# A change to a kernel

A Trainium2 kernel in raw Bass. Each change is traced through the code before it is run; then its result is given, and at the end why.

## The inputs

From the reference program:

~~~python
D_MODEL = 1024
BATCH = 1
SEQ = 256
DEPTH = 2
CHUNK = 64
Q_BLOCK = 128
EPS = 1e-6
FOX_HEAD_DIM = 64
FOX_WIDTH = D_MODEL // 4
FOX_HEADS = FOX_WIDTH // FOX_HEAD_DIM
HGRN_KEY_DIM = 128
HGRN_WIDTH = D_MODEL // 2
HGRN_HEADS = HGRN_WIDTH // 128
HGRN_VAL_DIM = HGRN_WIDTH // HGRN_HEADS
HGRN_FORGET_DIM = HGRN_HEADS * HGRN_KEY_DIM
S5_WIDTH = D_MODEL // 4
S5_GROUP = 16
S5_GROUPS = S5_WIDTH // S5_GROUP
S5_STATE = 64
MIX_WIDTH = FOX_WIDTH + HGRN_WIDTH + S5_WIDTH
D_FF = 2816
IN_SIZES = [FOX_WIDTH, FOX_WIDTH, FOX_WIDTH, FOX_HEADS,
            HGRN_FORGET_DIM, HGRN_FORGET_DIM, HGRN_WIDTH, HGRN_WIDTH,
            S5_WIDTH]
IN_WIDTH = sum(IN_SIZES)
IN_SPLITS = [int(v) for v in np.cumsum(IN_SIZES)[:-1]]
kernel_name = "hybrid_fox_hgrn2_s5_macaron"
~~~

The reference program's inputs, by name, type and shape:

~~~text
x: float32 [1, 256, 1024]
ffn1_norm: float32 [2, 1024]
ffn1_w_gate: float32 [2, 1024, 2816]
ffn1_w_up: float32 [2, 1024, 2816]
ffn1_w_down: float32 [2, 2816, 1024]
mix_norm: float32 [2, 1024]
w_in: float32 [2, 1024, 3076]
fox_f_bias: float32 [2, 4]
fox_q_gain: float32 [2, 64]
fox_k_gain: float32 [2, 64]
hgrn_lb: float32 [2, 512]
hgrn_o_gain: float32 [2, 512]
s5_lambda_re: float32 [2, 16, 64]
s5_lambda_im: float32 [2, 16, 64]
s5_log_step: float32 [2, 16]
s5_B_re: float32 [2, 16, 64, 16]
s5_B_im: float32 [2, 16, 64, 16]
s5_C_re: float32 [2, 16, 16, 64]
s5_C_im: float32 [2, 16, 16, 64]
s5_D: float32 [2, 256]
s5_glu_w: float32 [2, 256, 256]
s5_glu_b: float32 [2, 256]
w_out: float32 [2, 1024, 1024]
ffn2_norm: float32 [2, 1024]
ffn2_w_gate: float32 [2, 1024, 2816]
ffn2_w_up: float32 [2, 1024, 2816]
ffn2_w_down: float32 [2, 2816, 1024]
~~~

## The kernel

This version passes the check below. Parts that the changes do not touch are left out, as marked.

~~~python
from contextlib import ExitStack
import numpy as np
import concourse.bass as bass
from concourse import mybir
F32 = mybir.dt.float32
F32R = mybir.dt.float32r
U8 = mybir.dt.uint8
ALU = mybir.AluOpType
ACT = mybir.ActivationFunctionType
AX = mybir.AxisListType
P = 128
DEPTH = 2
T = 256
D = 1024
KT = D // P
FF = 2816
ITERS = FF // 256
FOX_HEADS, FOX_DIM = 4, 64
HEADS = 4
GROUPS, GROUP, STATE = 16, 16, 64
S5_TILES = GROUPS * STATE // P
CHUNK = 64
LAG = 4
NC = T // LAG
EPS = 1e-6
FFN_UNITS = 3 * ITERS
IN_UNITS = 12
OUT_UNITS = 4
UNITS = 2 * FFN_UNITS + IN_UNITS + OUT_UNITS
SPLIT_UNITS = 2 * FFN_UNITS
RING = 3
AHEAD = 2
VISITS = UNITS // RING
COLS = {}
_at = 0
for _name, _n in [("gain_mix", KT), ("gain_ffn2", KT), ("gain_next", KT), ("lam_re", S5_TILES),
                  ("lam_im", S5_TILES), ("log_step", S5_TILES), ("lb_logit", 2 * HEADS), ("later_layer", 1),
                  ("o_gain", HEADS), ("skip", 2), ("glu_b", 2), ("q_gain", 1), ("k_gain", 1), ("f_bias", 1),
                  ("w_forget", KT * FOX_HEADS), ("b_re", 2 * P), ("b_im", 2 * P),
                  ("c_re", S5_TILES * 32), ("c_im", S5_TILES * 32), ("glu_w", 512),
                  ("row_re", 2 * P), ("row_im", 2 * P), ("row_step", 2 * P), ("bt_re", S5_TILES * 32),
                  ("bt_im", S5_TILES * 32)]:
    COLS[_name] = (_at, _n)
    _at += _n
NPAR = _at
LEVELS = [1, 2, 4, 8, 16, 32, 64]
NLEV = len(LEVELS)
NSTEP = NLEV + 2
TWO_PI = 2.0 * np.pi
PI_A = 6.28125
PI_B = float(np.float32(np.round((TWO_PI - PI_A) * 2.0 ** 22) / 2.0 ** 22))
PI_C = float(np.float32(TWO_PI - PI_A - PI_B))
ROUND = 1.5 * 2.0 ** 23
SCALARS = [-2.0, 1.0, 0.0]
class Steps:
    def __init__(self, engine, sem, layer, per_layer):
        self.engine, self.sem, self.base, self.per_layer, self.n = engine, sem, layer * per_layer, per_layer, 0
    def mark(self, instruction):
        self.n += 1
        return instruction.then_inc(self.sem, 1)
    def wait(self):
        if self.n:
            self.engine.wait_ge(self.sem, self.base + self.n)
    def close(self):
        assert self.n == self.per_layer, f"{self.n} steps in a layer, not {self.per_layer}"
DVE_STEPS = 67
POOL_STEPS = 70
def build(nc, xT, stream, params, gain0, consts, masks, out):
    ctx = ExitStack()
    with ctx:
        def sb(name, shape, dt=F32, where=ctx):
            return where.enter_context(nc.sbuf_tensor(name, shape, dt))
        def sem(name):
            return ctx.enter_context(nc.semaphore(name))
# ... lines 75 to 80 left out
        rstd = sb("rstd", [P, T])
# ... lines 82 to 92 left out
        rows = sb("rows", [P, 8, 2 * P])
# ... lines 94 to 119 left out
        key = sb("key", [P, HEADS, T])
# ... lines 121 to 124 left out
        attn = sb("attn", [P, 2 * HEADS, P])
        attn_x = sb("attn_x", [P, HEADS, P])
        v_b = sb("v_b", [P, 2, 512])
        osq = orms[:, 0, :, :].rearrange("p h t -> p (h t)")
        orn = orms[:, 1, :, :].rearrange("p h t -> p (h t)")
        u = sb("u", [P, 2, T])
        s5a = rows[:, 0:4, :].rearrange("p a (j c) -> p (a j) c", j=4).rearrange("p (j a) c -> p j a c", a=2)
        s5b = rows[:, 4:8, :].rearrange("p a (j c) -> p (a j) c", j=4).rearrange("p (j a) c -> p j a c", a=2)
        xs = sb("xs", [P, S5_TILES, 2, NC + 1])
        y = trig_tmp[:, 0:4, :].rearrange("p (a b) t -> p a (b t)", a=2)
        z = trig_tmp[:, 4:8, :].rearrange("p (a b) t -> p a (b t)", a=2)
        bg = sb("bg", [P, HEADS, T])
        fqk = sb("fqk", [P, 2, 2, T])
        fsq = sb("fsq", [P, 2, 2 * T])
        fv = sb("fv", [P, 2, 256])
        fl = sb("fl", [4, 4, T])
        fox_out = fsq[:, 0, :].rearrange("p (a t) -> p a t", a=2)
        s5_out = cos[:, :, :].rearrange("p (m j) c -> p m (j c)", m=2)
        sc = sb("sc", [P, FOX_HEADS, 384])
        raw.append(rows[:, :, :].rearrange("p a t -> p (a t)"))
        pT = w_lag[:, :, :, :].rearrange("p a b c -> p (a b c)")
        fst = sb("fst", [P, 4, 8])
        ps = ctx.enter_context(nc.psum_tensor("ps", [P, 8 * 512], F32))
        def bank(b, n=1):
            return ps[:, b * 512:(b + n) * 512]
        def out_bank(n):
            return bank((n + 2) % 4)
        ident = con[:, 0:P]
        def head_row(hd, n):
            return ident[0:4, hd:hd + 1].broadcast_to([4, n])
        ones = con[:, P:2 * P]
        halves = con[:, 2 * P:3 * P]
        cmask = con[:, 3 * P:3 * P + 384]
        carry = con[:, 3 * P + 384:3 * P + 384 + T]
        def scalar(value, shape):
            at = 3 * P + 384 + T + SCALARS.index(value)
            col = con[:, at:at + 1]
            for _ in shape[2:]:
                col = col.unsqueeze(1)
            return col.broadcast_to(shape)
        def prm(name, a=0, n=None):
            at, size = COLS[name]
            return par[:, at + a:at + (size if n is None else a + n)]
        hgrn_out = ring[:, :, :, :].rearrange("p (h j) a c -> p h (j a c)", h=HEADS)
        raw_loaded = [sem(f"raw_loaded{s}") for s in range(4)]
# ... lines 170 to 231 left out
        af_ln = sem("af_ln")
        cum_ready = sem("cum_ready")
# ... lines 234 to 256 left out
            def load(n, slot):
                sp.dma_start(raw[slot][:, :], stream[bass.ds(n, 1), :, :].rearrange("o p c -> p (o c)")
                             ).then_inc(raw_loaded[slot], 16)
            def load_split(n, at, slot):
                sp.wait_ge(hi_written, n + 1)
                sp.wait_ge(lo_written, n + 1)
                load(at, slot)
# ... lines 264 to 297 left out
        def _(pool):
# ... lines 299 to 305 left out
            pool.dma_start(trig_tmp[:, 0:NLEV, :], masks).then_inc(consts_loaded, 16)
            def sum_squares(norm, first=False):
                for m in range(1, KT):
                    pool.wait_ge(sq_ready, norm * KT + m + 1)
                    if m == 1:
                        if not first:
                            pool.wait_ge(sums_done, norm)
                        a = sq[:, 0, :]
                    else:
                        pool.wait_ge(sumsq_added, norm * 7 + m - 1)
                        a = sumsq[:, :]
                    pool.tensor_tensor(sumsq[:, :], a, sq[:, m % 4, :], ALU.add).then_inc(sumsq_added, 1)
            sum_squares(0, first=True)
            with pool.Fori(0, DEPTH) as l:
# ... lines 320 to 324 left out
                def squared(r):
                    pc, psn = rot[:, r, 0, :], rot[:, r, 1, :]
                    qc, qs = rot[:, 1 - r, 0, :], rot[:, 1 - r, 1, :]
                    t1 = s5s[:, 11, :]
                    steps.wait()
                    steps.mark(pool.tensor_tensor(qc, pc, pc, ALU.mult))
                    pool.tensor_tensor(t1, psn, psn, ALU.mult)
                    steps.mark(pool.tensor_tensor(qs, pc, psn, ALU.mult))
                    steps.wait()
                    steps.mark(pool.tensor_tensor(qc, qc, t1, ALU.subtract))
                    steps.mark(pool.tensor_tensor(qs, qs, qs, ALU.add))
# ... lines 336 to 422 left out
        def _(e):
            def square(norm, m, first=False):
                if not first or m >= 4:
                    e.wait_ge(sumsq_added, norm * 7 + (m - 4 if m > 5 else 1 if m >= 4 else 0))
                e.activation(sq[:, m % 4, :], x[:, m, :], ACT.Square).then_inc(sq_ready, 1)
            def boundary(norm, hi_at, wait_x, gain):
                for m in range(KT):
                    wait_x(m)
                    if hi_at is None:
                        e.activation(h[:, m, :], x[:, m, :], ACT.Copy, scale=gain[:, m:m + 1]
                                     ).then_inc(h_ready, 1)
                    else:
                        e.activation(xg_hi[:, m, :], x[:, m, :], ACT.Copy, scale=gain[:, m:m + 1]
                                     ).then_inc(xg_hi_ready, 1)
                    square(norm, m)
            def split_hi(n, visit, slot):
                e.wait_ge(raw_loaded[slot], (visit + 1) * 16)
                e.wait_ge(units_done, n + 1)
                e.activation(hi[slot][:, :], raw[slot][:, :], ACT.Copy).then_inc(hi_written, 1)
            def ffn_start(n0, v0, norm, rstd_step):
                split_hi(n0 + 2, v0, 2)
                e.wait_ge(sums_done, norm + 1)
                e.activation(ln_ms[:, :], bank(7)[:, 0:T], ACT.Ln, scale=1.0 / D, bias=eps[:, :]
                             ).then_inc(rstd_steps, 1)
                e.wait_ge(rstd_steps, rstd_step)
                e.activation(rstd[:, :], ln_ms[:, :], ACT.Exp, scale=-0.5).then_inc(rstd_ready, 1)
                split_hi(n0 + 3, v0 + 1, 0)
            def ffn_steps(f, n0, v0, ahead, between=lambda: None, later=lambda: None):
                def gated(i, odd, after_silu=lambda: None, first=False):
                    e.wait_ge(gate_scaled, f * ITERS + i + 1)
                    e.activation(silu[:, :, :], gate[:, :, :], ACT.Silu).then_inc(silu_done, 1)
                    after_silu()
                    e.wait_ge(act_ready, f * ITERS + i + 1)
                    if not first:
                        e.wait_ge(units_done, n0 + i * 3 - 1 + RING)
                    e.activation(act_hi[odd][:, :, :], act[:, :, :], ACT.Copy).then_inc(act_hi_ready, 1)
                def split_three(i, first=False):
                    if not first:
                        split_hi(n0 + i * 3 + 5, v0 + i + 1, 2)
                    split_hi(n0 + i * 3 + 6, v0 + i + 2, 0)
                    split_hi(n0 + i * 3 + 7, v0 + i + 2, 1)
# ... lines 464 to 491 left out
            with e.Fori(0, DEPTH) as l:
# ... lines 493 to 496 left out
                def parameters():
                    e.wait_ge(par_loaded, l * 16 + 16)
                    e.activation(rows[:, 7, :], prm("row_step"), ACT.Exp)
                    e.activation(s5s[:, 0, :], prm("log_step"), ACT.Exp).then_inc(s5_dt, 1)
                    e.wait_ge(s5_args, l * 2 + 1)
                    e.activation(mag[:, :], s5s[:, 1, :], ACT.Exp).then_inc(s5_funs, 1)
                    e.activation(lbs[:, 2:4, :], lbs[:, 0:2, :], ACT.Exp).then_inc(s5_funs, 1)
                    e.wait_ge(s5_args, l * 2 + 2)
                    e.activation(s5s[:, 4, :], s5s[:, 3, :], ACT.Sin).then_inc(s5_funs, 1)
                    e.activation(s5s[:, 5, :], s5s[:, 3, :], ACT.Sin, scale=0.5).then_inc(s5_funs, 1)
                def row_functions():
                    e.wait_ge(row_args, l + 1)
                    e.activation(rows[:, 0, :], rows[:, 0, :], ACT.Exp).then_inc(row_funs, 1)
                    e.activation(rows[:, 2, :], rows[:, 1, :], ACT.Sin).then_inc(row_funs, 1)
                    e.activation(rows[:, 3, :], rows[:, 1, :], ACT.Sin, scale=0.5).then_inc(row_funs, 1)
                ffn_steps(l * 2, l * SPLIT_UNITS, l * VISITS, False, parameters, row_functions)
                def wait_x1(m):
                    e.wait_ge(x_ready, l * 24 + m + 1)
                boundary(l * 3 + 1, None, wait_x1, prm("gain_mix"))
                e.wait_ge(sums_done, l * 3 + 2)
                e.activation(ln_ms[:, :], bank(7)[:, 0:T], ACT.Ln, scale=1.0 / D, bias=eps[:, :]).then_inc(rstd_steps, 1)
                e.activation(rstd_tok[:, 2:4], bank(7)[:, T:T + 2], ACT.Ln, scale=1.0 / D, bias=eps[:, :]
                             ).then_inc(rstd_steps, 1)
# ... lines 520 to 522 left out
                e.activation(lag_out[:, :], bank(6)[:, 0:192], ACT.Copy).then_inc(lag_ready, 1)
                e.activation(rstd[:, :], ln_ms[:, :], ACT.Exp, scale=-0.5).then_inc(rstd_ready, 1)
                e.wait_ge(proj_dve, l * 9 + 3)
                e.activation(key[:, :, :], bf[:, :, :], ACT.Sigmoid).then_inc(bf_sig, 1)
                def values(n, dst):
                    e.wait_ge(rstd_ready, l * 3 + 2)
                    e.wait_ge(in_used, l * IN_UNITS + n + 1)
                    for t in range(2):
                        e.activation(dst(t), bank(4 + n % 2)[:, t * 256:(t + 1) * 256], ACT.Copy,
                                     scale=rstd_tok[:, t:t + 1]).then_inc(proj_act, 1)
                def fox_norm(w):
                    e.wait_ge(proj_dve, l * 9 + 6 + w)
                    e.activation(fsq[:, w, :], fqk[:, w, :, :].rearrange("p a t -> p (a t)"), ACT.Square
                                 ).then_inc(fsq_ready, 1)
                def fox_rms():
                    for w in range(2):
                        e.wait_ge(fsum_done, l * 2 + w + 1)
                        e.activation(fsq[:, w, :], bank(6 + w), ACT.Ln, scale=1.0 / FOX_DIM, bias=eps[:, :]
                                     ).then_inc(fln, 1)
                    for w in range(2):
                        e.wait_ge(fln, l * 2 + w + 1)
                        e.activation(fsq[:, w, :], fsq[:, w, :], ACT.Exp, scale=-0.5).then_inc(frn_ready, 1)
                def fox_exp(t):
                    e.wait_ge(max_ready, l * 2 + 2 - t)
                    for hd in range(FOX_HEADS):
                        part = sc[:, hd, 0:P] if t == 0 else sc[:, hd, P:384]
                        e.activation(part, part, ACT.Exp, bias=fst[:, 1, t * 4 + hd:t * 4 + hd + 1],
                                     accum_out=fst[:, 2, t * 4 + hd:t * 4 + hd + 1]).then_inc(exp_done, 1)
                pT_heads = pT.rearrange("p (h c) -> p h c", c=384)
                e.wait_ge(y_ready, l + 1)
                e.activation(z, y, ACT.Gelu_apprx_tanh).then_inc(z_ready, 1)
                e.wait_ge(glu_done, l + 1)
                for m in range(2):
                    last = e.activation(y[:, m, :], bank(7)[:, m * T:(m + 1) * T], ACT.Sigmoid,
                                        bias=prm("glu_b", m, 1))
                last.then_inc(sg_ready, 1)
                fox_norm(0)
                fox_norm(1)
                e.wait_ge(af_abs, l + 1)
                e.activation(fl[:, 1, :], fl[:, 1, :], ACT.Exp, scale=-1.0).then_inc(af_exp, 1)
                e.wait_ge(af_exp, l + 1)
                e.activation(fl[:, 1, :], fl[:, 1, :], ACT.Ln, bias=ones[0:4, 0:1]).then_inc(af_ln, 1)
                values(7, lambda t: v_b[:, t, 0:256])
                fox_rms()
                values(8, lambda t: v_b[:, t, 256:512])
                fox_exp(1)
                values(9, lambda t: fv[:, t, :])
                fox_exp(0)
                e.wait_ge(pt_done, l * 2 + 1)
                e.activation(pT_heads[:, 0:2, P:384], bank(6).rearrange("p (h c) -> p h c", c=T), ACT.Copy
                             ).then_inc(pt_act, 1)
                e.wait_ge(o_done, l + 1)
                e.activation(osq[:, :], bank(0, 2), ACT.Square).then_inc(osq_ready, 1)
                e.wait_ge(pt_done, l * 2 + 2)
                e.activation(pT_heads[:, :, 0:P], bank(6).rearrange("p (h c) -> p h c", c=P), ACT.Copy
                             ).then_inc(pt_act, 1)
                e.wait_ge(osum_done, l + 1)
                e.activation(orn[:, :], bank(2, 2), ACT.Ln, scale=1.0 / P, bias=eps[:, :]).then_inc(oln, 1)
                e.wait_ge(oln, l + 1)
                e.activation(osq[:, :], orn[:, :], ACT.Exp, scale=-0.5).then_inc(orn_ready, 1)
# ... lines 583 to 588 left out
                def wait_x2(m):
                    e.wait_ge(x_ready, l * 24 + 8 + m + 1)
                boundary(l * 3 + 2, l * 2 + 1, wait_x2, prm("gain_ffn2"))
                ffn_start(l * SPLIT_UNITS + FFN_UNITS, l * VISITS + 16, l * 3 + 2, l * 4 + 4)
                ffn_steps(l * 2 + 1, l * SPLIT_UNITS + FFN_UNITS, l * VISITS + 16, True)
                def wait_x3(m):
                    e.wait_ge(x_ready, l * 24 + 16 + m + 1)
                boundary(l * 3 + 3, l * 2 + 2, wait_x3, prm("gain_next"))
        @block.tensor
        def _(pe):
            def three(acc, w_hi, w_lo, a_hi, a_lo, start, stop):
                pe.matmul(acc, w_hi, a_hi, start=start, stop=False, skip_group_check=True)
                pe.matmul(acc, w_hi, a_lo, start=False, stop=False, skip_group_check=True)
                return pe.matmul(acc, w_lo, a_hi, start=False, stop=stop, skip_group_check=True)
            def down_acc(m):
                return bank(m // 2)[:, (m % 2) * T:(m % 2 + 1) * T]
            def row_sums(norm, tokens):
                pe.wait_ge(consts_loaded, 32)
                pe.wait_ge(sumsq_added, norm * 7 + 7)
                last = pe.matmul(bank(7)[:, 0:T], ones, sumsq[:, :], start=True, stop=True)
                if tokens:
                    for t in range(2):
                        last = pe.matmul(bank(7)[:, T + t:T + t + 1], sumsq[:, t * P:(t + 1) * P], ones[:, 0:1],
                                         start=True, stop=True, skip_group_check=True)
                last.then_inc(sums_done, 1)
# ... lines 614 to 629 left out
                def gate_up(half, n, slot, b, first):
                    pe.wait_ge(lo_written, n + 1 + RING)
                    for m in range(2):
                        for k in range(KT):
                            w = k * 256 + m * P
                            last = three(bank(b + m)[:, half * T:(half + 1) * T], hi[slot][:, w:w + P],
                                         lo[slot][:, w:w + P], xg_hi[:, k, :], xg_lo[:, k, :],
                                         k == 0, k == KT - 1)
                    last.then_inc(units_done, 1)
# ... lines 639 to 667 left out
            with pe.Fori(0, DEPTH) as l:
                ffn(l * 2, l * SPLIT_UNITS, l * 3)
                dve_units = [0, 1, 2, 3, 4, 5, 6, 10, 11]
                def unit_loaded(n):
                    pe.wait_ge(raw_loaded[n % RING], (l * VISITS + ITERS + n // RING + 1) * 16)
                def unit_ready(n):
                    if n - 2 in dve_units:
                        pe.wait_ge(proj_dve, l * 9 + dve_units.index(n - 2) + 1)
                    elif n >= 2:
                        pe.wait_ge(proj_act, l * 6 + (n - 2 - 7) * 2 + 2)
                def project(n, at_tile={}):
                    unit_ready(n)
                    unit_loaded(n)
                    b = bank(4 + n % 2)
                    for k in range(KT):
                        if k in at_tile:
                            at_tile[k]()
                        if n == 0:
                            pe.wait_ge(h_ready, l * KT + k + 1)
                        for m in range(2):
                            last = pe.matmul(b[:, m * T:(m + 1) * T],
                                             raw[n % RING][:, k * 256 + m * P:k * 256 + m * P + P], h[:, k, :],
                                             start=k == 0 and m == 0, stop=k == KT - 1, skip_group_check=True)
                    last.then_inc(in_used, 1)
                def project_tokens(n, at_tile={}):
                    unit_ready(n)
                    unit_loaded(n)
                    b = bank(4 + n % 2)
                    for k in range(KT):
                        if k in at_tile:
                            at_tile[k]()
                        for t in range(2):
                            last = pe.matmul(b[:, t * 256:(t + 1) * 256], h[:, k, t * P:(t + 1) * P],
                                             raw[n % RING][:, k * 256:(k + 1) * 256],
                                             start=k == 0 and t == 0, stop=k == KT - 1, skip_group_check=True)
                    last.then_inc(in_used, 1)
# ... lines 704 to 719 left out
                def lag_matrix():
                    pe.wait_ge(tables_ready, l * 2 + 2)
                    for h in range(2):
                        for part, name in enumerate(("bt_re", "bt_im")):
                            for q in range(4):
                                jj = q * 2 + h
                                last = pe.matmul(bank(6)[32 * q:32 * q + 32, h * 96:(h + 1) * 96],
                                                 prm(name, jj * 32, 32), c_out[:, part, jj, 0:3, :],
                                                 start=h == 0 and part == 0, stop=part == 1, skip_group_check=True)
                    last.then_inc(lag_done, 1)
                def level(n):
                    b = bank(2 * (n % 2), 2)
                    pe.wait_ge(kq_ready, l * (NSTEP - 1) + max(n, 1))
                    if n == 0:
                        pe.wait_ge(bu_read, l + 1)
                    if n >= 2:
                        pe.wait_ge(lev_read, l * NSTEP + n - 1)
                    for hd in range(HEADS):
                        if n == NSTEP - 1:
                            last = pe.matmul(b[:, hd * P:(hd + 1) * P], key[:, hd, 0:P], qd[:, hd, P:T],
                                             start=True, stop=True, skip_group_check=True)
                            continue
                        for t in range(2):
                            i = hd * 2 + t
                            tok = slice(t * P, (t + 1) * P)
                            if n == 0:
                                last = pe.matmul(b[:, i * P:(i + 1) * P], key[:, hd, tok], bq[:, hd, tok],
                                                 start=True, stop=True, skip_group_check=True)
                            else:
                                c = qd[:, hd, tok].rearrange("p (n s k) -> p n s k", s=2, k=LEVELS[n - 1])
                                last = pe.matmul(b[:, i * P // 2:(i + 1) * P // 2], key[:, hd, tok], c[:, :, 1, :],
                                                 start=True, stop=True, skip_group_check=True)
                    last.then_inc(lev_done, 1)
                def fox_sums(w):
                    pe.wait_ge(fsq_ready, l * 2 + w + 1)
                    if w == 0:
                        pe.wait_ge(y_ready, l + 1)
                    pe.matmul(bank(6 + w), halves, fsq[:, w, :], start=True, stop=True).then_inc(fsum_done, 1)
# ... lines 758 to 778 left out
                def s5_glu():
                    pe.wait_ge(z_ready, l + 1)
                    for m in range(2):
                        for k in range(2):
                            last = pe.matmul(bank(7)[:, m * T:(m + 1) * T], prm("glu_w", k * T + m * P, P),
                                             z[:, k, :], start=k == 0, stop=k == 1, skip_group_check=True)
                    last.then_inc(glu_done, 1)
                def fox_scores(t, first):
                    n, tok = (t + 1) * P, slice(t * P, (t + 1) * P)
                    dst = lambda hd: bank(6 + hd % 2)[:, hd // 2 * n:(hd // 2 + 1) * n]
                    def products(pair):
                        if pair == 0 and t == 1:
                            pe.wait_ge(fqk_ready, l * 2 + 2)
                            pe.wait_ge(cum_ready, l + 1)
                            pe.wait_ge(frn_ready, l * 2 + 2)
                        elif pair == 0:
                            pe.wait_ge(sc_read, l * 2 + 1)
                        for hd in (2 * pair, 2 * pair + 1):
                            r = 64 * (hd % 2)
                            pe.matmul(dst(hd), fqk[r:r + 64, 0, pair, tok], fqk[r:r + 64, 1, pair, 0:n],
                                      start=True, stop=False, skip_group_check=True)
                    def sums(hd):
                        pe.matmul(dst(hd), fl[:, 2, tok], head_row(hd, n), start=False, stop=False,
                                  skip_group_check=True)
                        last = pe.matmul(dst(hd), head_row(hd, P), fl[:, 3, 0:n], start=False, stop=True,
                                         skip_group_check=True)
                        if hd == FOX_HEADS - 1:
                            last.then_inc(sc_done, 1)
                    steps = [lambda: products(0), lambda: sums(0), lambda: sums(1), lambda: products(1),
                             lambda: sums(2), lambda: sums(3)]
                    return {first + i: step for i, step in enumerate(steps)}
                def fox_transposes(t):
                    if t == 1:
                        pe.wait_ge(p_ready, l * 2 + 1)
                        pe.wait_ge(sc_read, l * 2 + 2)
                    else:
                        pe.wait_ge(p_ready, l * 2 + 2)
                        pe.wait_ge(pt_act, l * 2 + 1)
                    i = 0
                    for hd in range(FOX_HEADS):
                        for part in ((1, 2) if t == 1 else (0,)):
                            last = pe.transpose(ps[:, 6 * 512 + i * P:6 * 512 + (i + 1) * P],
                                                sc[:, hd, part * P:(part + 1) * P], ident)
                            i += 1
                    last.then_inc(pt_done, 1)
# ... lines 824 to 838 left out
                def hgrn_output():
                    pe.wait_ge(lev_read, l * NSTEP + NSTEP)
                    pe.wait_ge(proj_act, l * 6 + 4)
                    for hd in range(HEADS):
# ... lines 843 to 847 left out
                        pe.matmul(o[:, at + P:at + T], v_b[:, 0, w], attn_x[:, hd, :], start=True, stop=False,
                                  skip_group_check=True)
                        last = pe.matmul(o[:, at + P:at + T], v_b[:, 1, w], attn[:, hd * 2 + 1, :], start=False,
                                         stop=True, skip_group_check=True)
                    last.then_inc(o_done, 1)
                def hgrn_sums():
                    pe.wait_ge(osq_ready, l + 1)
                    for b in range(2):
                        last = pe.matmul(bank(2 + b), ones, osq[:, b * 512:(b + 1) * 512], start=True, stop=True)
                    last.then_inc(osum_done, 1)
                lag_matrix()
                project(0)
                row_sums(l * 3 + 1, True)
                project(1)
                project(2, {0: s5_input})
                project(3)
                project(4)
                project(5, {2: s5_output})
                project(6, {1: lambda: level(0), 3: lambda: level(1), 5: s5_glu})
                pe.wait_ge(sg_ready, l + 1)
                for k in range(KT):
                    last = pe.matmul(bank(7)[0:4, 0:T], prm("w_forget", k * 4, 4), h[:, k, :], start=k == 0,
                                     stop=k == KT - 1)
                last.then_inc(af_done, 1)
                pe.wait_ge(af_abs, l + 1)
                project_tokens(7, {2: lambda: level(2), 5: lambda: level(3)})
                project_tokens(8, {1: lambda: level(4), 3: lambda: fox_sums(0), 4: lambda: fox_sums(1),
                                   6: lambda: level(5)})
                project_tokens(9, {1: lambda: level(6), **fox_scores(1, 2)})
                level(7)
                project(10, {1: lambda: level(8), **fox_scores(0, 2)})
                fox_transposes(1)
                hgrn_output()
                project(11, {2: lambda: fox_transposes(0), 3: hgrn_sums, 6: fox_output})
                def project_out(n, tiles, last_part):
                    for k in tiles:
                        if k < 2:
# ... lines 885 to 911 left out
        def _(v):
            def acc(m):
                return bank(m // 2)[:, (m % 2) * T:(m % 2 + 1) * T]
            def split_lo(n, slot):
                v.wait_ge(hi_written, n + 1 + RING)
                v.tensor_tensor(lo[slot][:, :], raw[slot][:, :], hi[slot][:, :].bitcast(F32), ALU.subtract
                                ).then_inc(lo_written, 1)
            def rest_of_x(f, m, gain):
                if f is None:
                    return
                v.wait_ge(xg_hi_ready, f * KT + m + 1)
                v.scalar_tensor_tensor(xg_lo[:, m, :], x[:, m, :], gain[:, m:m + 1], xg_hi[:, m, :].bitcast(F32),
                                       ALU.mult, ALU.subtract).then_inc(xg_lo_ready, 1)
            def boundary(wait_acc, scale, f, gain, acc=acc):
                for m in range(KT):
                    wait_acc(m)
                    v.scalar_tensor_tensor(x[:, m, :], acc(m), scale, x[:, m, :], ALU.mult, ALU.add
                                           ).then_inc(x_ready, 1)
                    if m >= 1:
                        rest_of_x(f, m - 1, gain)
                rest_of_x(f, KT - 1, gain)
# ... lines 933 to 946 left out
            def ffn_steps(f, n0, norm, ahead, between=lambda: None):
                def split_three(i, first=False):
                    if not first:
                        split_lo(n0 + i * 3 + 5, 2)
                    split_lo(n0 + i * 3 + 6, 0)
                    split_lo(n0 + i * 3 + 7, 1)
# ... lines 953 to 978 left out
            with v.Fori(0, DEPTH) as l:
# ... lines 980 to 1059 left out
                def wait_ffn1(m):
                    if m < KT - 2:
                        v.wait_ge(acc_done, l * 6 + m // 2 + 1)
                    else:
                        v.wait_ge(units_done, l * SPLIT_UNITS + FFN_UNITS + RING)
                boundary(wait_ffn1, 0.5, None, prm("gain_mix"))
                wide = rstd[:, :].unsqueeze(1).broadcast_to([P, 2, T])
                def take_lags():
                    v.wait_ge(in_used, l * IN_UNITS + 1)
                    r = rstd[:, :].rearrange("p (c i) -> p i c", i=LAG)
                    for m in range(2):
                        last = v.tensor_tensor(u[:, m, :].rearrange("p (i c) -> p i c", i=LAG),
                                               bank(4)[:, m * T:(m + 1) * T].rearrange("p (c i) -> p i c", i=LAG), r,
                                               ALU.mult)
                    last.then_inc(proj_dve, 1)
                def take(n, dst):
                    v.wait_ge(in_used, l * IN_UNITS + n + 1)
                    v.tensor_tensor(dst, bank(4 + n % 2).rearrange("p (m t) -> p m t", m=2), wide, ALU.mult
                                    ).then_inc(proj_dve, 1)
                def s5_scan():
# ... lines 1080 to 1099 left out
                    v.tensor_tensor(xs[:, :, 0, 1:], s5a[:, :, 0, :], s5b[:, :, 1, :], ALU.subtract)
                    v.tensor_tensor(xs[:, :, 1, 1:], s5a[:, :, 1, :], s5b[:, :, 0, :], ALU.add).then_inc(xs_ready, 1)
                def extend(n):
                    v.wait_ge(lev_done, l * NSTEP + n + 1)
                    size, f = LEVELS[n - 1], span[n - 1]
                    if n == NLEV:
                        v.tensor_tensor(qd[:, :, T - size:], qd[:, :, T - size:],
                                        f[:, :, 2:3].broadcast_to([P, HEADS, size]), ALU.mult)
                        v.tensor_tensor(key[:, :, 0:size], key[:, :, 0:size],
                                        f[:, :, 1:2].broadcast_to([P, HEADS, size]), ALU.mult).then_inc(kq_ready, 1)
                        return
                    blocks = [P, HEADS * T // (2 * size), size]
                    pair = f[:, :, :].rearrange("p h (n s) -> p (h n) s", s=2)
                    q = qd[:, :, :].rearrange("p h (n s k) -> p (h n) s k", s=2, k=size)[:, :, 1, :]
                    k = key[:, :, :].rearrange("p h (n s k) -> p (h n) s k", s=2, k=size)[:, :, 0, :]
                    v.tensor_tensor(q, q, pair[:, :, 0:1].broadcast_to(blocks), ALU.mult)
                    v.tensor_tensor(k, k, pair[:, :, 1:2].broadcast_to(blocks), ALU.mult).then_inc(kq_ready, 1)
                def scores(n):
                    v.wait_ge(lev_done, l * NSTEP + n + 1)
                    b = bank(2 * (n % 2), 2)
                    if n == 0:
                        v.tensor_tensor(attn[:, :, :], b.rearrange("p (i t) -> p i t", t=P),
                                        ident.unsqueeze(1).broadcast_to([P, 2 * HEADS, P]), ALU.mult
                                        ).then_inc(lev_read, 1)
                        return
                    if n == NSTEP - 1:
                        v.tensor_copy(attn_x[:, :, :].rearrange("p h t -> p (h t)"), b[:, 0:HEADS * P]
                                      ).then_inc(lev_read, 1)
                        return
                    v.wait_ge(lev_read, l * NSTEP + n)
                    v.memset(tick[:, :], 0.0)
                    size = LEVELS[n - 1]
                    m = mask[:, (n - 1) * P:n * P].rearrange("p (n s k) -> p n s k", s=2, k=size)[:, :, 1, :]
                    v.copy_predicated(attn[:, :, :].rearrange("p i (n s k) -> p i n s k", s=2, k=size)[:, :, :, 1, :],
                                      m.unsqueeze(1).broadcast_to([P, 2 * HEADS, P // (2 * size), size]),
                                      b[:, 0:512].rearrange("p (i n k) -> p i n k", i=2 * HEADS, k=size)
                                      ).then_inc(lev_read, 1)
# ... lines 1137 to 1158 left out
                for m in range(2):
                    last = v.scalar_tensor_tensor(y[:, m, :], u[:, m, :], prm("skip", m, 1),
                                                  bank(6)[:, m * T:(m + 1) * T], ALU.mult, ALU.add)
                last.then_inc(y_ready, 1)
                take(5, fqk[:, 0, :, :])
                scores(0)
                extend(1)
                scores(1)
                take(6, fqk[:, 1, :, :])
                v.wait_ge(sg_ready, l + 1)
                by_lag = lambda t: t.rearrange("p m (i c) -> p m i c", i=LAG)
                for m in range(2):
                    last = v.tensor_tensor(s5_out[:, m, :].rearrange("p (c i) -> p i c", i=LAG), by_lag(z)[:, m, :, :],
                                           by_lag(y)[:, m, :, :], ALU.mult)
                last.then_inc(mix_s5, 1)
                v.wait_ge(af_done, l + 1)
                st.mark(v.tensor_tensor(fl[:, 0, :], bank(7)[0:4, 0:T], rstd[0:4, :], ALU.mult))
                st.wait()
                st.mark(v.tensor_scalar(fl[:, 0, :], fl[:, 0, :], prm("f_bias")[0:4, :], None, ALU.add))
                st.wait()
                st.mark(v.tensor_scalar(fl[:, 1, :], fl[:, 0, :], -1.0, None, ALU.mult))
                st.wait()
                v.tensor_tensor(fl[:, 1, :], fl[:, 1, :], fl[:, 0, :], ALU.max).then_inc(af_abs, 1)
                extend(2)
                scores(2)
                v.wait_ge(af_ln, l + 1)
                st.mark(v.tensor_scalar(fl[:, 0, :], fl[:, 0, :], 0.0, None, ALU.min))
                st.wait()
                st.mark(v.tensor_tensor(fl[:, 0, :], fl[:, 0, :], fl[:, 1, :], ALU.subtract))
                st.wait()
                st.mark(v.tensor_tensor_scan(fl[:, 2, :], ones[0:4, 0:1].broadcast_to([4, T]), fl[:, 0, :], 0.0,
                                             ALU.mult, ALU.add))
                st.wait()
                v.tensor_scalar(fl[:, 3, :], fl[:, 2, :], -1.0, None, ALU.mult).then_inc(cum_ready, 1)
                extend(3)
                scores(3)
                extend(4)
                scores(4)
                st.mark(v.tensor_scalar(fst[:, 0, 0:1], prm("q_gain"), FOX_DIM ** -0.5, None, ALU.mult))
                st.wait()
                for w in range(2):
                    v.wait_ge(frn_ready, l * 2 + w + 1)
                    t = fqk[:, w, :, :].rearrange("p a t -> p (a t)")
                    v.scalar_tensor_tensor(t, t, fst[:, 0, 0:1] if w == 0 else prm("k_gain"), fsq[:, w, :],
                                           ALU.mult, ALU.mult).then_inc(fqk_ready, 1)
                def fox_mask(t):
                    v.wait_ge(sc_done, l * 2 + 2 - t)
                    at, n = t * P, (t + 1) * P
                    for odd in range(2):
                        last = v.tensor_tensor(sc[:, odd:4:2, at:at + n],
                                               bank(6 + odd)[:, 0:2 * n].rearrange("p (h s) -> p h s", h=2),
                                               cmask[:, at:at + n].unsqueeze(1).broadcast_to([P, 2, n]), ALU.add)
                    last.then_inc(sc_read, 1)
                    v.wait_ge(sc_read, l * 2 + 2 - t)
# ... lines 1213 to 1216 left out
                def fox_probabilities(t):
                    v.wait_ge(exp_done, l * 8 + 8 - 4 * t)
                    at, n = t * P, (t + 1) * P
                    st.mark(v.reciprocal(fst[:, 3, t * 4:t * 4 + 4], fst[:, 2, t * 4:t * 4 + 4]))
                    st.wait()
                    v.tensor_tensor(sc[:, :, at:at + n], sc[:, :, at:at + n],
                                    fst[:, 3, t * 4:t * 4 + 4].unsqueeze(2).broadcast_to([P, 4, n]), ALU.mult
                                    ).then_inc(p_ready, 1)
# ... lines 1225 to 1251 left out
                def wait_out(m):
                    if m % 2 == 0:
                        v.wait_ge(out_unit_done, l * OUT_UNITS + m // 2 + 1)
                boundary(wait_out, 1.0, l * 2 + 1, prm("gain_ffn2"),
                         lambda m: out_bank(m // 2)[:, (m % 2) * T:(m % 2 + 1) * T])
                ffn_steps(l * 2 + 1, l * SPLIT_UNITS + FFN_UNITS, l * 3 + 2, True)
                def wait_ffn2(m):
                    if m < KT - 2:
                        v.wait_ge(acc_done, l * 6 + 3 + m // 2 + 1)
                    else:
                        v.wait_ge(units_done, l * SPLIT_UNITS + 2 * FFN_UNITS + RING)
                boundary(wait_ffn2, 0.5, l * 2 + 2, prm("gain_next"))
def _tiles(w, cols):
    k = w.shape[0] // P
    return w.reshape(k, P, cols // 256, 256).transpose(2, 1, 0, 3).reshape(cols // 256, P, k * 256)
def _unit_stream(inputs, l):
    def ffn(name):
        g = _tiles(inputs[name + "_w_gate"][l], FF)
        u = _tiles(inputs[name + "_w_up"][l], FF)
        d = inputs[name + "_w_down"][l].reshape(ITERS, 2, P, D).transpose(0, 2, 1, 3).reshape(ITERS, P, 2 * D)
        order = [g[0], u[0]]
        for i in range(1, ITERS):
            order += [g[i], u[i], d[i - 1]]
        return order + [d[ITERS - 1]]
# ... lines 1276 to 1282 left out
    w_in = list(_tiles(cols, IN_UNITS * 256))
    w_out = list(_tiles(inputs["w_out"][l], D))
    return ffn("ffn1") + w_in + w_out + ffn("ffn2")
def _params(inputs, l):
    par = np.zeros((P, NPAR), np.float32)
    def put(name, a):
        at, n = COLS[name]
        par[:a.shape[0], at:at + n] = a
    def cols(v):
        return v.reshape(-1, P).T
    place = [4 * (n % 2) + n // 2 for n in range(S5_TILES)]
    def states(v):
        return cols(v)[:, place]
    def by_row(v):
        return np.repeat(v.reshape(2, 4, 1, P), 32, axis=2).reshape(2, P, P).transpose(1, 0, 2).reshape(P, 2 * P)
    put("gain_mix", cols(inputs["mix_norm"][l]))
    put("gain_ffn2", cols(inputs["ffn2_norm"][l]))
    put("gain_next", cols(inputs["ffn1_norm"][(l + 1) % DEPTH]))
    put("lam_re", states(inputs["s5_lambda_re"][l].reshape(-1)))
    put("lam_im", states(inputs["s5_lambda_im"][l].reshape(-1)))
    put("log_step", states(np.repeat(inputs["s5_log_step"][l], STATE)))
    put("row_re", by_row(inputs["s5_lambda_re"][l].reshape(-1)))
    put("row_im", by_row(inputs["s5_lambda_im"][l].reshape(-1)))
    put("row_step", by_row(np.repeat(inputs["s5_log_step"][l], STATE)))
    put("lb_logit", np.concatenate([cols(inputs["hgrn_lb"][d]) for d in range(DEPTH)], axis=1))
    put("later_layer", np.full((P, 1), 1.0 if l else 0.0, np.float32))
    put("o_gain", cols(inputs["hgrn_o_gain"][l]))
    put("skip", cols(inputs["s5_D"][l]))
    put("glu_b", cols(inputs["s5_glu_b"][l]))
    put("q_gain", np.tile(inputs["fox_q_gain"][l], 2)[:, None])
    put("k_gain", np.tile(inputs["fox_k_gain"][l], 2)[:, None])
    put("f_bias", inputs["fox_f_bias"][l][:, None])
    forget = inputs["w_in"][l][:, 3 * 256:3 * 256 + FOX_HEADS]
    put("w_forget", forget.reshape(KT, P, FOX_HEADS).transpose(1, 0, 2).reshape(P, -1))
    put("glu_w", inputs["s5_glu_w"][l].reshape(2, P, 256).transpose(1, 0, 2).reshape(P, -1))
    for name, src in (("b_re", "s5_B_re"), ("b_im", "s5_B_im")):
        w = inputs[src][l]
        a = np.zeros((P, 2, P), np.float32)
        for g in range(GROUPS):
            r, c = (g * GROUP) % P, (g % 2) * STATE
            a[r:r + GROUP, g // 8, c:c + STATE] = w[g].T
        put(name, a.reshape(P, -1))
    for name, src, turn in (("c_re", "s5_C_re", 1), ("c_im", "s5_C_im", 1), ("bt_re", "s5_B_re", 0),
                            ("bt_im", "s5_B_im", 0)):
        w = inputs[src][l]
        a = np.zeros((P, S5_TILES, 32), np.float32)
        for g in range(GROUPS):
            r, c = (g % 2) * STATE, (g % 2) * GROUP
            a[r:r + STATE, g // 2, c:c + GROUP] = w[g].T if turn else w[g]
        put(name, a[:, place, :].reshape(P, -1))
    return par
def _constants():
    i = np.arange(P)
    causal = np.where(i[:, None] >= i[None, :], 0.0, -1e30)
    carry = np.tile((np.arange(T) % CHUNK != 0).astype(np.float32), (P, 1))
    con = np.concatenate([np.eye(P), np.ones((P, P)), (i[:, None] // 64 == i[None, :] // 64),
                          causal, np.zeros((P, P)), causal, carry,
                          np.tile(np.array(SCALARS), (P, 1))], axis=1).astype(np.float32)
    masks = []
    for size in LEVELS:
        masks.append((i[:, None] // (2 * size) == i[None, :] // (2 * size))
                     & (i[:, None] % (2 * size) < size) & (i[None, :] % (2 * size) >= size))
    return con, np.stack(masks, axis=1).astype(np.float32)
def kernel(**inputs):
    import concourse.bacc as bacc
    from concourse.bass_utils import run_bass_kernel_spmd
    inputs = {k: np.asarray(v) for k, v in inputs.items()}
# ... lines 1350 to 1359 left out
    args = {n: nc.dram_tensor(n, a.shape, mybir.dt.from_np(a.dtype), kind="ExternalInput").ap()
            for n, a in arrays.items()}
    out = nc.dram_tensor("out", (P, KT, T), F32, kind="ExternalOutput").ap()
# ... lines 1363 to 1366 left out
~~~

## The check

Each version is built for the chip and then run in the instruction-level simulator with its race detector on. The run must end, and the outputs must be finite and agree with the reference within bounds. A version can fail by a data race, a semaphore race, a deadlock, NaN or inf, wrong values, a read of memory that it has not written, or a refusal by the build. The simulator fills memory that was never written with NaN and refuses most reads of bytes that still belong to an earlier tile. The race detector takes semaphore waits and drains, with what follows from them, as order. Queue order serves between TensorE's matmuls and transposes, except in the row-tile case below; on another engine it does not order a compute instruction's write after an earlier compute instruction's read, whatever the distance. It also counts as data races, when nothing orders them, two engines on one PSUM bank and 32-partition quadrant, reads included; two matmuls from different row tiles of one tiling mode into one bank and quadrant; and two Pool instructions in which different Q7 cores both read or both write the same 16 partitions, the cores being counted from each operand's start partition. A wait on an engine's compute instruction covers its earlier compute instructions. Most reads of SBUF or PSUM bytes last written under another tensor's name are refused, padding included.

## Change 1, to the kernel above

~~~diff
--- before.py
+++ after.py
@@ -22,6 +22,7 @@
 CHUNK = 64
 LAG = 4
 NC = T // LAG
+GATES = 64 + FOX_HEADS
 EPS = 1e-6
 FFN_UNITS = 3 * ITERS
 IN_UNITS = 12
@@ -36,7 +37,7 @@
 for _name, _n in [("gain_mix", KT), ("gain_ffn2", KT), ("gain_next", KT), ("lam_re", S5_TILES),
                   ("lam_im", S5_TILES), ("log_step", S5_TILES), ("lb_logit", 2 * HEADS), ("later_layer", 1),
                   ("o_gain", HEADS), ("skip", 2), ("glu_b", 2), ("q_gain", 1), ("k_gain", 1), ("f_bias", 1),
-                  ("w_forget", KT * FOX_HEADS), ("b_re", 2 * P), ("b_im", 2 * P),
+                  ("w_forget", KT * GATES), ("query_rows", 2), ("key_rows", 2 * FOX_HEADS), ("b_re", 2 * P), ("b_im", 2 * P),
                   ("c_re", S5_TILES * 32), ("c_im", S5_TILES * 32), ("glu_w", 512),
                   ("row_re", 2 * P), ("row_im", 2 * P), ("row_step", 2 * P), ("bt_re", S5_TILES * 32),
                   ("bt_im", S5_TILES * 32)]:
@@ -46,6 +47,7 @@
 LEVELS = [1, 2, 4, 8, 16, 32, 64]
 NLEV = len(LEVELS)
 NSTEP = NLEV + 2
+KEY_ROWS = (4, 5, 0, 1)
 TWO_PI = 2.0 * np.pi
 PI_A = 6.28125
 PI_B = float(np.float32(np.round((TWO_PI - PI_A) * 2.0 ** 22) / 2.0 ** 22))
@@ -137,7 +139,7 @@
         fqk = sb("fqk", [P, 2, 2, T])
         fsq = sb("fsq", [P, 2, 2 * T])
         fv = sb("fv", [P, 2, 256])
-        fl = sb("fl", [4, 4, T])
+        fl = sb("fl", [GATES, 6, T])
         fox_out = fsq[:, 0, :].rearrange("p (a t) -> p a t", a=2)
         s5_out = cos[:, :, :].rearrange("p (m j) c -> p m (j c)", m=2)
         sc = sb("sc", [P, FOX_HEADS, 384])
@@ -150,8 +152,6 @@
         def out_bank(n):
             return bank((n + 2) % 4)
         ident = con[:, 0:P]
-        def head_row(hd, n):
-            return ident[0:4, hd:hd + 1].broadcast_to([4, n])
         ones = con[:, P:2 * P]
         halves = con[:, 2 * P:3 * P]
         cmask = con[:, 3 * P:3 * P + 384]
@@ -561,7 +561,7 @@
                 e.wait_ge(af_abs, l + 1)
                 e.activation(fl[:, 1, :], fl[:, 1, :], ACT.Exp, scale=-1.0).then_inc(af_exp, 1)
                 e.wait_ge(af_exp, l + 1)
-                e.activation(fl[:, 1, :], fl[:, 1, :], ACT.Ln, bias=ones[0:4, 0:1]).then_inc(af_ln, 1)
+                e.activation(fl[:, 1, :], fl[:, 1, :], ACT.Ln, bias=ones[0:GATES, 0:1]).then_inc(af_ln, 1)
                 values(7, lambda t: v_b[:, t, 0:256])
                 fox_rms()
                 values(8, lambda t: v_b[:, t, 256:512])
@@ -798,9 +798,7 @@
                             pe.matmul(dst(hd), fqk[r:r + 64, 0, pair, tok], fqk[r:r + 64, 1, pair, 0:n],
                                       start=True, stop=False, skip_group_check=True)
                     def sums(hd):
-                        pe.matmul(dst(hd), fl[:, 2, tok], head_row(hd, n), start=False, stop=False,
-                                  skip_group_check=True)
-                        last = pe.matmul(dst(hd), head_row(hd, P), fl[:, 3, 0:n], start=False, stop=True,
+                        last = pe.matmul(dst(hd), fl[:, 3, tok], fl[:, KEY_ROWS[hd], 0:n], start=False, stop=True,
                                          skip_group_check=True)
                         if hd == FOX_HEADS - 1:
                             last.then_inc(sc_done, 1)
@@ -866,7 +864,7 @@
                 project(6, {1: lambda: level(0), 3: lambda: level(1), 5: s5_glu})
                 pe.wait_ge(sg_ready, l + 1)
                 for k in range(KT):
-                    last = pe.matmul(bank(7)[0:4, 0:T], prm("w_forget", k * 4, 4), h[:, k, :], start=k == 0,
+                    last = pe.matmul(bank(7)[0:GATES, 0:T], prm("w_forget", k * GATES, GATES), h[:, k, :], start=k == 0,
                                      stop=k == KT - 1)
                 last.then_inc(af_done, 1)
                 pe.wait_ge(af_abs, l + 1)
@@ -1172,9 +1170,9 @@
                                            by_lag(y)[:, m, :, :], ALU.mult)
                 last.then_inc(mix_s5, 1)
                 v.wait_ge(af_done, l + 1)
-                st.mark(v.tensor_tensor(fl[:, 0, :], bank(7)[0:4, 0:T], rstd[0:4, :], ALU.mult))
+                st.mark(v.tensor_tensor(fl[:, 0, :], bank(7)[0:GATES, 0:T], rstd[0:GATES, :], ALU.mult))
                 st.wait()
-                st.mark(v.tensor_scalar(fl[:, 0, :], fl[:, 0, :], prm("f_bias")[0:4, :], None, ALU.add))
+                st.mark(v.tensor_scalar(fl[:, 0, :], fl[:, 0, :], prm("f_bias")[0:GATES, :], None, ALU.add))
                 st.wait()
                 st.mark(v.tensor_scalar(fl[:, 1, :], fl[:, 0, :], -1.0, None, ALU.mult))
                 st.wait()
@@ -1186,10 +1184,16 @@
                 st.wait()
                 st.mark(v.tensor_tensor(fl[:, 0, :], fl[:, 0, :], fl[:, 1, :], ALU.subtract))
                 st.wait()
-                st.mark(v.tensor_tensor_scan(fl[:, 2, :], ones[0:4, 0:1].broadcast_to([4, T]), fl[:, 0, :], 0.0,
+                st.mark(v.tensor_tensor_scan(fl[:, 2, :], ones[0:GATES, 0:1].broadcast_to([GATES, T]), fl[:, 0, :], 0.0,
                                              ALU.mult, ALU.add))
                 st.wait()
-                v.tensor_scalar(fl[:, 3, :], fl[:, 2, :], -1.0, None, ALU.mult).then_inc(cum_ready, 1)
+                cum = fl[:, 2, :]
+                v.tensor_scalar(fl[:, 3, :], cum, prm("query_rows", 0, 1)[0:GATES, :], prm("query_rows", 1, 1)[0:GATES, :],
+                                ALU.mult, ALU.add)
+                for hd in range(FOX_HEADS):
+                    last = v.tensor_scalar(fl[:, KEY_ROWS[hd], :], cum, prm("key_rows", 2 * hd, 1)[0:GATES, :],
+                                           prm("key_rows", 2 * hd + 1, 1)[0:GATES, :], ALU.mult, ALU.add)
+                last.then_inc(cum_ready, 1)
                 extend(3)
                 scores(3)
                 extend(4)
@@ -1311,9 +1315,18 @@
     put("glu_b", cols(inputs["s5_glu_b"][l]))
     put("q_gain", np.tile(inputs["fox_q_gain"][l], 2)[:, None])
     put("k_gain", np.tile(inputs["fox_k_gain"][l], 2)[:, None])
-    put("f_bias", inputs["fox_f_bias"][l][:, None])
-    forget = inputs["w_in"][l][:, 3 * 256:3 * 256 + FOX_HEADS]
-    put("w_forget", forget.reshape(KT, P, FOX_HEADS).transpose(1, 0, 2).reshape(P, -1))
+    rows = np.r_[0:FOX_HEADS, 64:64 + FOX_HEADS]
+    bias, query, key = np.zeros((GATES, 1)), np.zeros((GATES, 2)), np.zeros((GATES, FOX_HEADS, 2))
+    bias[rows, 0] = np.tile(inputs["fox_f_bias"][l], 2)
+    query[0:FOX_HEADS, 0] = query[64:, 1] = 1.0
+    for hd in range(FOX_HEADS):
+        key[64 + hd, hd, 0], key[hd, hd, 1] = -1.0, 1.0
+    put("f_bias", bias)
+    put("query_rows", query)
+    put("key_rows", key.reshape(GATES, -1))
+    forget = np.zeros((D, GATES), np.float32)
+    forget[:, rows] = np.tile(inputs["w_in"][l][:, 3 * 256:3 * 256 + FOX_HEADS], 2)
+    put("w_forget", forget.reshape(KT, P, GATES).transpose(1, 0, 2).reshape(P, -1))
     put("glu_w", inputs["s5_glu_w"][l].reshape(2, P, 256).transpose(1, 0, 2).reshape(P, -1))
     for name, src in (("b_re", "s5_B_re"), ("b_im", "s5_B_im")):
         w = inputs[src][l]
~~~

### Trace

1. The hunks, in order.
   - `GATES = 64 + FOX_HEADS` = 68, and `KEY_ROWS = (4, 5, 0, 1)`.
   - `COLS`: `w_forget` goes from 32 to 544 columns; `query_rows` (2) and `key_rows` (8) are new. Later names shift.
   - `fl` goes from [4, 4, T] to [68, 6, T]; `head_row` is removed.
   - ACT: the Ln bias becomes `ones[0:GATES, 0:1]`.
   - PE: `sums` becomes one K=68 matmul in banks 6 and 7. The forget projection writes `bank(7)[0:68, 0:T]`.
   - DVE: the gate chain runs on 68 rows. Five `tensor_scalar` replace one before `cum_ready`.
   - `_params`: new layouts for the three tables and `f_bias`.

2. Host tables. `rows` is 0..3 and 64..67. `np.tile(..., 2)` of a (1024, 4) slice gives (1024, 8), which matches `forget[:, rows]`. The reshape puts weight k, column c at `k*68 + c`, and the kernel reads `prm("w_forget", k * GATES, GATES)`: k=0 reads 0..67, k=3 reads 204..271, k=7 reads 476..543, the last column. `key.reshape(GATES, -1)` puts head hd at columns 2hd and 2hd+1, as read. For `f_bias`, `query_rows` and `key_rows`, `put` writes 68 rows of a zeroed array, so no unset host value appears. `FOX_HEADS` is defined above `GATES`. Layout is consistent.

3. Algebra: does the single matmul still give cum[t] − cum[s]? Row 3 of `fl` is `cum*query0 + query1`: cum in partitions 0..3, 1 in 64..67, 0 elsewhere. The key row for hd=2 has 1 in partition 2, −cum in partition 66 and 0 elsewhere. The sum over 68 partitions is cum_2[t]·1 + 1·(−cum_2[s]). Partition 0 gives cum_0·0, partition 64 gives 1·0. Heads 0 and 3 follow the same pattern at 0/64 and 3/67. The result equals that of the two removed matmuls.

4. Can an unused partition bring in NaN? In partitions 4..63 weights and bias are zero, so gate 0, |0| = 0, Exp gives 1, Ln(1+1) gives about 0.693, and min(0,0) − 0.693 = −0.693. The scan ends near −177. Multiplied by zero and plus zero, this stays finite. `rstd` is full width, from a ones matmul, so partitions 64..67 get the same scale as 0..3.

5. In-place reuse on DVE. The order is scan (reads `fl[:, 0, :]`, writes row 2, marked), `st.wait()`, then writes to rows 3, 4, 5, 0, 1. Does the write to row 0 pass the scan's read? `st.wait()` waits for the scan's own mark, covering read and write. Row 1 was last read by the marked subtract, earlier still, and last written by ACT's Ln, for which `v.wait_ge(af_ln, l + 1)` stands. All five new instructions read only row 2 and `par`, and their destinations are distinct from one another and from row 2, so none needs a wait on its neighbour. The Trainium skill's Vector page warns that a same-engine read after write needs a semaphore; the one such edge, scan to `cum`, has it.

6. Step count. Marked instructions before: multiply, add, negate, min, subtract, scan. After: the same six; the old negation of cum was unmarked and so are the five new ones. `DVE_STEPS = 67` remains right. `cum_ready` is still one increment per layer, on the last of the five; by the check, a wait on it covers the four earlier ones. PE waits `cum_ready, l + 1` in `products(0)` of t=1, ahead of every `sums`: 1 in layer 0, 2 in layer 1.

7. Next layer: does DVE overwrite `fl` while PE still reads it? The first write is row 0, after `v.wait_ge(af_done, l + 1)`. In layer 1 that is 2, raised by PE's forget matmul, which comes after layer 0's `fox_scores(1, 2)` and `fox_scores(0, 2)`. TensorE completes matmuls in program order, and that wait covers all those reads. Rows 3, 4 and 5 are written later still. ACT writes row 1 only after `af_abs`. Inside a layer, no printed line writes `fl` between `cum_ready` and the t=0 scores.

8. Bank 7 now takes quadrants 0 to 2 instead of 0. Earlier users: `s5_glu` wrote all 128 partitions, and ACT's Sigmoid reads them. PE's `pe.wait_ge(sg_ready, l + 1)` orders the forget write after that read; older ACT and DVE reads precede it through `z_ready` and `y_ready`. Afterwards DVE reads [0:68], and PE waits `af_abs, l + 1` before `project_tokens(7, ...)`; the next bank 7 write, `fox_sums(1)`, is later. ACT touches the bank again after `fsum_done`. The zero region for M=68 is partitions 0..95, and nothing else accumulates there at the time.

9. Accumulation and row tiles in `fox_scores`. For t=1, n=256: head 0 uses bank 6 columns 0..255, head 2 columns 256..511; heads 1 and 3 likewise in bank 7. `products(0)` starts, `sums(0)` and `sums(1)` add, then `products(1)` starts and clears the banks' bits. Are heads 0 and 1 finished by then? The step dictionary runs both sums first, so yes. For bank 7, `products` uses 64-row tiles at row 64 and the new sum K=68, hence the whole array height: not two row tiles of one mode, and heads in one bank share the same r. The one `sc_done` increment remains on hd=3.

10. Legality. Each new `tensor_scalar` has SBUF input and output at partition 0 and two fp32 [68, 1] pointer scalars of one dtype, which the Trainium skill's Vector page permits. The bias pointer and the broadcast scan operand have 68 partitions. Matmul sizes K=68, M=128, N≤256 and K=128, M=68, N=256 fit one bank. Stationary and moving operands of the sum both start at partition 0.

11. Reads of `par`. The DMA lines for `par` are left out; the shown `f_bias` read precedes the new ones and `k_gain` and `gain_ffn2` reads on DVE follow them, so both ends are bracketed. `par` grows 522 columns, 2088 bytes, and `fl` 2048 bytes. The SBUF total cannot be formed from printed lines. No printed line still calls `head_row`.

12. Weighing. The riskiest access is the overwrite of `fl` rows 0 and 1 as key rows; the scan's `st.wait()` closes it inside a layer and `af_done` across layers. The remaining doubt is 4136 bytes of SBUF against an unseen total. The forecast is a pass.

Verdict before the run: it passes the check (chance of passing: 86 in 100).

### Result

The version passed the check. It also gave the right result on a Trainium2 chip.

## Why change 1 passed

A near version failed with a data race:

~~~text
PsumBankConflict: PSUM bank conflict (core 0): PE WRITE(ps) and the earlier PE WRITE(ps) both use PSUM bank 7, partitions 0-31, and nothing orders them: the earlier instruction is PE instruction #1980 and engine PE is only synchronized with PE instructions through #1962. PSUM collision: two Tensor Engine matmuls from different row tiles (stationary operands at SBUF partitions 64 and 0, tiling mode 64x128) write the same PSUM bank quadrant (partitions 0-127 and 0-127) without ordering. The PE array runs different row tiles of one tiling mode concurrently; on trn2 this is NRT error 1004 (PSUM_COLLISION) at 4 or more fp32 columns per matmul and silently wrong sums at 1-2 columns.
[cut]
~~~

From that version to this one:

~~~diff
--- before.py
+++ after.py
@@ -23,5 +23,5 @@
 LAG = 4
 NC = T // LAG
-GATES = 32 + FOX_HEADS
+GATES = 64 + FOX_HEADS
 EPS = 1e-6
 FFN_UNITS = 3 * ITERS
@@ -1316,10 +1316,10 @@
     put("q_gain", np.tile(inputs["fox_q_gain"][l], 2)[:, None])
     put("k_gain", np.tile(inputs["fox_k_gain"][l], 2)[:, None])
-    rows = np.r_[0:FOX_HEADS, 32:32 + FOX_HEADS]
+    rows = np.r_[0:FOX_HEADS, 64:64 + FOX_HEADS]
     bias, query, key = np.zeros((GATES, 1)), np.zeros((GATES, 2)), np.zeros((GATES, FOX_HEADS, 2))
     bias[rows, 0] = np.tile(inputs["fox_f_bias"][l], 2)
-    query[0:FOX_HEADS, 0] = query[32:, 1] = 1.0
+    query[0:FOX_HEADS, 0] = query[64:, 1] = 1.0
     for hd in range(FOX_HEADS):
-        key[32 + hd, hd, 0], key[hd, hd, 1] = -1.0, 1.0
+        key[64 + hd, hd, 0], key[hd, hd, 1] = -1.0, 1.0
     put("f_bias", bias)
     put("query_rows", query)
~~~

The fragile place is bank 7 in `fox_scores`. For odd heads `r = 64 * (hd % 2)` is 64, so `products` starts with a 64-partition stationary operand at SBUF partition 64, and the new `sums` adds to the same bytes with `fl[:, 3, tok]`, which starts at partition 0. No semaphore stands between them.

The near version had `GATES = 32 + FOX_HEADS`, so K was 36. Its message shows two matmuls in tiling mode 64x128 with stationary operands at partitions 64 and 0, writing bank 7 unordered. The 36 rows evidently took a 64-row tile: row tiles 64 and 0 of one mode. The pair is likely `products` and `sums` of head 1; the message does not name it.

`GATES = 64 + FOX_HEADS` makes K 68, which cannot fit 64 rows. The sum then takes the whole array height, so it is not another row tile of the 64-row mode, and TensorE order serves. The deciding rule, that different row tiles must not access one bank at once, is in the message and the Trainium skill's PSUM page; that K=36 takes a 64-row tile is inferred from the message. In the kernel before the change the K=4 sums presumably sat in a smaller row tile, so another mode than the 64-row products; no message shows their mode, but that kernel passes the check with the same start partitions. The near version on a chip: not run.

The trace in hindsight. The forecast was right. Step 9 decided it: the sum with K=68 takes "the whole array height", so it and `products` are "not two row tiles of one mode". The near version's message bears that out, though the step did not say how narrow the margin was: at K=36 the same lines collide. Steps 5 and 7 close the reuse of `fl` rows 0 and 1, by the scan's `st.wait()` and by `af_done`. The run settles the doubt of step 12, the 4136 added bytes against an unseen SBUF total: the build found room. Step 11 rested on left-out lines for the load of `par`, and on bracketing reads.

To carry over. When matmuls that accumulate into one PSUM bank change their contraction size, work out the row tile of each from the start partition and its tiling mode from K and M: two row tiles of one mode in one bank and quadrant need a wait or an explicit drain between them, while a K above 64 takes the full height.
